# A change to a kernel

A Trainium2 kernel in raw Bass. Each change is traced through the code before it is run; then its result is given, and at the end why.

## The inputs

From the reference program:

~~~python
D_MODEL = 1024
BATCH = 1
SEQ = 512
DEPTH = 2
CTX_LEN = 256
GRID_W = 64
HEAD_DIM = 64
D_MIX = D_MODEL
GROUP_W = D_MIX // 4
Q_BLOCK = 128
ROPE_THETA = 10000.0
NORM_EPS = 1e-6
D_FF = 2816
MLA_HEADS = 4
MLA_Q_RANK = 256
MLA_KV_RANK = 128
MLA_NOPE = 64
MLA_ROPE = 32
MLA_V = 64
RWKV_HEADS = 4
RWKV_N = 64
RWKV_W_LORA = 32
RWKV_A_LORA = 32
RWKV_G_LORA = 64
RWKV_LNX_EPS = 64e-5
NA_HEADS = 4
NA_WIN_R = 8
NA_WIN_C = 16
GQA_Q_HEADS = 4
GQA_KV_HEADS = 2
MLA_COLS = MLA_Q_RANK + MLA_KV_RANK + MLA_ROPE
RWKV_COLS = 3 * GROUP_W + 2 * RWKV_W_LORA + 2 * RWKV_A_LORA + RWKV_G_LORA
NA_COLS = 3 * GROUP_W
GQA_COLS = (GQA_Q_HEADS + 2 * GQA_KV_HEADS) * HEAD_DIM
N_IN_COLS = MLA_COLS + RWKV_COLS + NA_COLS + GQA_COLS
MIX_SPLITS = [MLA_COLS, MLA_COLS + RWKV_COLS, MLA_COLS + RWKV_COLS + NA_COLS]
kernel_name = 'hybrid_parallel_group_diffusion_trunk'
~~~

The reference program's inputs, by name, type and shape:

~~~text
x: float32 [1, 512, 1024]
c: float32 [1, 1024]
ctx: float32 [1, 256, 1024]
c_ctx: float32 [1024]
w_mod: float32 [2, 1024, 9216]
b_mod: float32 [2, 9216]
norm_ffn1: float32 [2, 1024]
ffn1_w_gu: float32 [2, 1024, 5632]
ffn1_w_down: float32 [2, 2816, 1024]
norm_mix: float32 [2, 1024]
w_in: float32 [2, 1024, 2656]
w_out: float32 [2, 1024, 1024]
mla_q_norm: float32 [2, 256]
mla_kv_norm: float32 [2, 128]
mla_w_uq: float32 [2, 256, 384]
mla_w_ukv: float32 [2, 128, 512]
mla_qn: float32 [2, 96]
mla_kn: float32 [2, 96]
rwkv_shift: float32 [2, 2, 960]
rwkv_w0: float32 [2, 2, 256]
rwkv_w2: float32 [2, 2, 32, 256]
rwkv_a0: float32 [2, 2, 256]
rwkv_a2: float32 [2, 2, 32, 256]
rwkv_g2: float32 [2, 64, 256]
rwkv_k_k: float32 [2, 256]
rwkv_k_a: float32 [2, 256]
rwkv_r_k: float32 [2, 4, 64]
rwkv_lnx_g: float32 [2, 256]
rwkv_lnx_b: float32 [2, 256]
na_qn: float32 [2, 64]
na_kn: float32 [2, 64]
na_rpb: float32 [2, 4, 15, 31]
gqa_qn: float32 [2, 64]
gqa_kn: float32 [2, 64]
norm_ffn2: float32 [2, 1024]
ffn2_w_gu: float32 [2, 1024, 5632]
ffn2_w_down: float32 [2, 2816, 1024]
~~~

## The kernel

This version passes the check below. Parts that the changes do not touch are left out, as marked.

~~~python
from contextlib import ExitStack
import numpy as np
import concourse.bass as bass
from concourse import mybir
F32 = mybir.dt.float32
F32R = mybir.dt.float32r
ACT = mybir.ActivationFunctionType
ALU = mybir.AluOpType
AXX = mybir.AxisListType.X
P = 128
D_MODEL, SEQ, CTX, DEPTH, D_FF = 1024, 512, 256, 2, 2816
GRID_W, HEAD = 64, 64
KD = D_MODEL // P
NT = SEQ + CTX
LAT, CTXT = slice(0, SEQ), slice(SEQ, NT)
NF = D_FF // P
NFH = NF // 2
# ... lines 18 to 26 left out
U_QC, U_KV, U_KR, U_RW, U_WA, U_GD, U_NQ, U_NK, U_GQ, U_GK = 0, 2, 3, 4, 10, 11, 12, 14, 16, 18
U_TILES = 19
COLS = {}
# ... lines 30 to 33 left out
    COLS[_name] = (_n, _n + _w)
    _n += _w
NCOL = _n
CONSTS = ["ident", "ones", "ones64", "rot_g", "rot_m", "sel_kr", "ident2"]
class Signal:
    def __init__(self, sem, first=0):
        self.sem, self.base = sem, first
    def at(self, n):
        return self.base + n
    def phase_end(self, n):
        self.base += n
def build_trunk(nc, A, stop=None):
    with ExitStack() as ctx:
        start = (nc.sbuf_base + 63) // 64 * 64
        R_H = start
        R_N = R_H + KD * NT * 4
        R_G = R_N + 2 * KD * NT * 4
        R_W = R_G + 2 * NFH * NT * 4
        R_T = R_W + 6 * NFH * P * 4
        arena_size = nc.sbuf_usable_end - start
        ctx.enter_context(nc.sbuf_tensor("arena", [P, (arena_size - 64) // 4], F32))
        place = {"T": R_T}
        def at(name, shape, off, dt=F32):
            return nc.alloc_sbuf_tensor_at(name, shape, dt, offset=off)
        def tmp(name, shape, dt=F32):
            n = 4 * int(np.prod(shape[1:]))
            t = at(name, shape, place["T"], dt)
            place["T"] += (n + 31) // 32 * 32
            assert place["T"] <= start + arena_size, (name, place["T"])
            return t
        TOK = NT * 4
# ... lines 65 to 80 left out
        K_ = {n: const[:, i, :] for i, n in enumerate(CONSTS)}
        cols_all = tmp("cols", [P, DEPTH, NCOL])
        mod_all = tmp("mod", [P, DEPTH, 2, N_MOD])
        cols, mod = [cols_all[:, i, :] for i in range(DEPTH)], [mod_all[:, i, :, :] for i in range(DEPTH)]
        moda = tmp("moda", [P, 2, KD])
# ... lines 86 to 91 stand in the diff
        silu_g = tmp("silu_g", [P, NT])
# ... lines 93 to 101 stand in the diff
        def sem(name, first=0):
            return Signal(ctx.enter_context(nc.semaphore(name)), first)
# ... lines 104 to 108 left out
        setup_loaded = sem("setup_loaded")
        cond_step, cond_ready = sem("cond_step"), sem("cond_ready")
# ... lines 111 to 116 stand in the diff
                                                               sem("hn_hi_ready"), sem("hn_lo_ready"))
        moda_ready = sem("moda_ready")
# ... lines 119 to 124 left out
        def col(name, j=0, rows=slice(0, P)):
            a = COLS[name][0] + j
            return cols_all[rows, layer[0], a:a + 1]
# ... lines 128 to 147 left out
        def product(pe, s, kt, out, mov_hi, mov_lo, nt, tile_ready=None):
            spans = [(0, 512), (512, NT)] if nt == NT else [(0, 512)]
            for k in range(kt):
                if tile_ready is not None:
                    pe.wait_ge(tile_ready.sem, tile_ready.at(k + 1))
                for w, m in ((w_hi[s], mov_hi), (w_hi[s], mov_lo), (w_lo[s], mov_hi)):
                    for a, b in spans:
                        mm = pe.matmul(out[:, a:b], w[:, k, :], m[:, k, a:b],
# ... lines 156 to 166 stand in the diff
                dve.tensor_tensor(mod[l][:, w, j0:j1],
                                  ps[:, bank, 2 * j0:2 * j1].rearrange("p (j w) -> p w j", w=2)[:, w, :],
                                  cols[l][:, a + j0:a + j1], ALU.add).then_inc(mod_ready.sem, 1)
            n += 2
            dve.wait_ge(mod_ready.sem, mod_ready.at(n))
            for part in (2, 8):
                b0, b1 = max(j0, part * KD), min(j1, (part + 1) * KD)
                if b0 < b1:
                    v = mod[l][:, :, b0:b1]
                    dve.tensor_scalar(v, v, 0.5, None, ALU.mult).then_inc(mod_ready.sem, 1)
# ... lines 177 to 183 stand in the diff
                @block.sync
                def _(sp):
                    sp.dma_start(c_raw[:, :], A["cT"]).then_inc(setup_loaded.sem, 16)
                    sp.dma_start(cols_all[:, :, :], A["cols"]).then_inc(setup_loaded.sem, 16)
                    for i, (a, b) in enumerate(FIRST_LOADS):
                        sp.dma_start(w_mod_first[:, a:b, :],
                                     A["wmod"][0, a:b].rearrange("j p n -> p j n")).then_inc(mod_loaded[i].sem, 16)
                    sp.wait_ge(setup_loaded.sem, 80)
                @block.gpsimd
                def _(pool):
                    for x in lo_ready + block_done + evacuated + [silu_ready, glu_ready]:
                        pool.sem_inc(x.sem, 1)
                    pool.sem_inc(mod_used.sem, MOD_SLOTS)
                    pool.wait_ge(setup_loaded.sem, 80)
                    pool.tensor_tensor(sum_sq[:, :], h[:, 0, :], h[:, 0, :], ALU.mult).then_inc(sq_summed.sem, 1)
                    for k in range(1, KD):
                        pool.tensor_tensor(h_sq[:, :], h[:, k, :], h[:, k, :], ALU.mult).then_inc(h_squared.sem, 1)
                        pool.wait_ge(h_squared.sem, k)
                        pool.wait_ge(sq_summed.sem, k)
                        pool.tensor_tensor(sum_sq[:, :], sum_sq[:, :], h_sq[:, :], ALU.add).then_inc(sq_summed.sem, 1)
                        if k < KD - 1:
                            pool.wait_ge(sq_summed.sem, k + 1)
                @block.scalar
                def _(act):
                    act.dma_start(h[:, :, :], A["xT"]).then_inc(setup_loaded.sem, 16)
                    act.dma_start(const[:, :, :], A["consts"]).then_inc(setup_loaded.sem, 16)
                    act.dma_start(small[:, :], A["small"]).then_inc(setup_loaded.sem, 16)
                    act.wait_ge(setup_loaded.sem, 80)
                    act.activation(cond[:, 0, :], c_raw[:, :], ACT.Tanh, scale=0.5).then_inc(cond_step.sem, 1)
                @block.vector
                def _(dve):
                    dve.wait_ge(cond_step.sem, 1)
                    dve.scalar_tensor_tensor(out=cond[:, 1, :], in0=cond[:, 0, :], scalar=1.0, in1=c_raw[:, :],
# ... lines 217 to 233 stand in the diff
            for i in range(MOD_SLOTS):
                mod_loaded[i].phase_end(16)
        def norm_act(act, nt, between):
# ... lines 237 to 243 left out
            for k in range(KD):
                act.wait_ge(moded_ready.sem, moded_ready.at(k + 1))
                act.activation(hn_hi[:, k, 0:nt], moded[:, k % 2, 0:nt], ACT.Copy).then_inc(hn_hi_ready.sem, 1)
# ... lines 247 to 257 left out
        def square_residual(pool, s, tile, n, summed, first=False):
# ... lines 259 to 276 left out
        def norm_dve(dve, nt, gain, part, between):
# ... lines 278 to 285 left out
            def lo(k):
# ... lines 287 to 316 left out
        def ffn(l, which, nt, mod_plan=None, more=True):
            part = 0 if which == 0 else 6
            gain = "n1" if which == 0 else "n2"
            PER_HALF = NFH + KD // 2
# ... lines 321 to 326 stand in the diff
                uses.append([n + NFH * (i < steps[hf]) + (i < extra[hf]) for i, n in enumerate(uses[-1])])
            def mod_load(sp, slot, column, done):
                sp.wait_ge(mod_used.sem, done)
                sp.dma_start(w_mod[slot][:, :], A["wmod"][ml, column]).then_inc(mod_loaded[slot].sem, 16)
            with nc.Block() as block:
# ... lines 332 to 348 left out
                def _(pool):
                    norm_pool(pool, nt)
                    if more:
                        square_residuals(pool, KD // 2)
                @block.scalar
                def _(act):
                    norm_act(act, nt, lambda: [split_hi(act, s, KD, 0) for s in range(2)])
                    def gate_up(i, half, last):
                        b0 = half * PER_HALF
                        nk = NFH if last else KD
                        split_hi(act, 0, nk, i + (b0 + 1))
                        act.wait_ge(silu_ready.sem, i + silu_ready.at(half * NFH))
                        act.activation(tanh_g[:, 0:nt], ps_slot[0][:, 0:nt], ACT.Tanh,
                                       scale=0.5).then_inc(tanh_ready.sem, 1)
                        split_hi(act, 1, nk, i + (b0 + 1))
                        act.wait_ge(glu_ready.sem, i + glu_ready.at(half * NFH + 1))
                        act.activation(g_hi[:, bass.ds(i, 1), 0:nt].rearrange("p a t -> p (a t)"), glu[:, 0:nt],
                                       ACT.Copy).then_inc(g_hi_ready.sem, 1)
# ... lines 367 to 381 left out
                def _(dve):
                    norm_dve(dve, nt, gain, part, lambda: [split_lo(dve, s, KD, 0) for s in range(2)])
# ... lines 384 to 389 stand in the diff
                                                 in1=ps_slot[0][:, 0:nt], op0=ALU.add,
                                                 op1=ALU.mult).then_inc(silu_ready.sem, 1)
                        split_lo(dve, 1, nk, i + (b0 + 1))
                        dve.wait_ge(silu_ready.sem, i + silu_ready.at(half * NFH + 1))
# ... lines 394 to 396 left out
                        dve.wait_ge(g_hi_ready.sem, i + g_hi_ready.at(half * NFH + 1))
# ... lines 398 to 403 stand in the diff
                            if not last:
                                split_lo(dve, s, NFH, i + (done + 1))
                            elif half == 0:
                                split_lo(dve, s, KD, PER_HALF)
                            add_residual(dve, s, i * 2 + s, nt, part + 2, i + block_done[s].at(done + 1))
                    for half in range(2):
                        with dve.Fori(0, NFH - 1) as i:
# ... lines 411 to 417 stand in the diff
                        down(KD // 2 - 1, half, True)
# ... lines 419 to 428 stand in the diff
                        product(pe, 0, KD, ps_slot[0], hn_hi, hn_lo, nt, hn_lo_ready if first else None)
# ... lines 430 to 437 stand in the diff
                            for s in range(2):
# ... lines 439 to 453 stand in the diff
                                pe.wait_ge(lo_ready[s].sem, i + lo_ready[s].at(b0 + NFH + 1))
                                pe.wait_ge(evacuated[s].sem, i + evacuated[s].at(half * KD // 2))
                                product(pe, s, NFH, ps_slot[s], g_hi, g_lo, nt)
            norm_end()
            stream_end(2 * PER_HALF)
            for x in (tanh_ready, silu_ready, glu_ready, g_hi_ready, g_lo_ready):
                x.phase_end(NF)
            for s in range(2):
                evacuated[s].phase_end(KD)
# ... lines 463 to 468 stand in the diff
        def in_proj(l):
# ... lines 470 to 473 left out
                def _(sp):
                    with sp.Fori(0, pairs) as i:
                        for s in range(2):
                            load_block(sp, s, A["win"][l, i * 2 + s], KD, i)
                @block.gpsimd
                def _(pool):
                    norm_pool(pool, NT)
# ... lines 481 to 503 left out
                def _(dve):
                    norm_dve(dve, NT, "nm", 3, lambda: [split_lo(dve, s, KD, 0) for s in range(2)])
                    with dve.Fori(1, pairs) as i:
                        for s in range(2):
                            split_lo(dve, s, KD, i)
# ... lines 509 to 543 left out
                def _(sp):
                    with sp.Fori(0, pairs) as i:
                        for s in range(2):
                            load_block(sp, s, A["wout"][l, i * 2 + s], KD, i)
                @block.gpsimd
                def _(pool):
                    square_residuals(pool, 0)
                @block.scalar
                def _(act):
                    with act.Fori(0, pairs) as i:
                        for s in range(2):
                            split_hi(act, s, KD, i)
                @block.vector
                def _(dve):
                    for s in range(2):
                        split_lo(dve, s, KD, 0)
                    def step(i, last):
                        for s in range(2):
                            if not last:
                                split_lo(dve, s, KD, i + 1)
                            add_residual(dve, s, i * 2 + s, nt, 5, i + block_done[s].at(1))
                    with dve.Fori(0, pairs - 1) as i:
                        step(i, False)
                    step(pairs - 1, True)
                @block.tensor
                def _(pe):
                    with pe.Fori(0, pairs) as i:
                        for s in range(2):
                            pe.wait_ge(lo_ready[s].sem, i + lo_ready[s].at(1))
                            pe.wait_ge(evacuated[s].sem, i + evacuated[s].at(0))
                            product(pe, s, KD, ps_slot[s], hn_hi, hn_lo, nt)
# ... lines 575 to 594 left out
        mix_loaded = sem("mix_loaded")
        hsq_ready, hms_ready, hln_done, hrstd_ready, hnorm_ready = (sem("hsq_ready"), sem("hms_ready"), sem("hln_done"),
                                                                    sem("hrstd_ready"), sem("hnorm_ready"))
        rot_ready, rot_c_ready, rot_s_ready, roped = sem("rot_ready"), sem("rot_c_ready"), sem("rot_s_ready"), sem("roped")
        proj_ready, proj_copied = sem("proj_ready"), sem("proj_copied")
        def head_norms():
# ... lines 601 to 611 left out
            first = len(out)
# ... lines 613 to 617 left out
        def qkv(l):
            units, first = head_norms()
            groups = (range(0, first), range(first, len(units)))
            roped_units = [n for n, x in enumerate(units) if x[6] is not None]
# ... lines 622 to 628 stand in the diff
                    sp.dma_start(w_mla[:, :], A["mla"][l]).then_inc(mix_loaded.sem, 16)
                    sp.dma_start(rope[:, :, :], A["rope"]).then_inc(mix_loaded.sem, 16)
                    sp.dma_start(bias[:, :, :], A["bias"][l]).then_inc(mix_loaded.sem, 16)
                    sp.wait_ge(mix_loaded.sem, mix_loaded.at(48))
                @block.scalar
                def _(act):
# ... lines 635 to 654 left out
                    for gi, g in enumerate(groups):
# ... lines 656 to 658 left out
                                rstd_of(n - 1)
                        rstd_of(g[-1])
# ... lines 661 to 666 stand in the diff
                                else:
                                    act.activation(v_mla[:, 3 * (m - 8):3 * (m - 7), :].rearrange("p a b -> p (a b)"),
                                                   ps_proj, ACT.Copy).then_inc(proj_copied.sem, 1)
                            act.wait_ge(proj_copied.sem, proj_copied.at(N_PROJ))
                @block.tensor
                def _(pe):
# ... lines 673 to 684 left out
                    def rotate(n):
# ... lines 686 to 690 left out
                        if r >= 2:
                            pe.wait_ge(rot_s_ready.sem, rot_s_ready.at(r - 1))
                        pe.matmul(ps[0:rows.stop, 4 + r % 2, :], rotm, tiles[0][:, LAT], start=True,
                                  stop=True).then_inc(rot_ready.sem, 1)
                    def projections():
                        pe.wait_ge(mix_loaded.sem, mix_loaded.at(48))
# ... lines 697 to 704 stand in the diff
                                    out = ps_proj[0:MLA_D, a:e]
                                    if m < 4:
# ... lines 707 to 720 left out
                    for gi, g in enumerate(groups):
                        for n in g:
                            sums(n)
                            if n > g[0]:
                                rotate(n - 1)
# ... lines 726 to 731 stand in the diff
                    for n in roped_units:
                        r = rope_no[n]
                        tiles, rows, tab = units[n][0], units[n][1], units[n][6]
                        pool.wait_ge(hnorm_ready.sem, hnorm_ready.at(n + 1))
                        if r >= 2:
                            pool.wait_ge(roped.sem, roped.at(r - 1))
                        pool.tensor_tensor(rot_c[rows, r % 2, :], tiles[0][:, LAT], rope[rows, tab, :],
                                           ALU.mult).then_inc(rot_c_ready.sem, 1)
                @block.vector
                def _(dve):
                    dve.wait_ge(mix_loaded.sem, mix_loaded.at(48))
# ... lines 743 to 749 left out
                    def apply_rope(n):
# ... lines 751 to 761 left out
                        dve.tensor_tensor(tiles[0][:, LAT], rot_c[rows, r % 2, :], rot_s[rows, :],
                                          ALU.add).then_inc(roped.sem, 1)
# ... lines 764 to 770 left out
            for x, n in ((mix_loaded, 48), (hsq_ready, sq_no[NU]), (hms_ready, sq_no[NU]), (hln_done, NU),
                         (hrstd_ready, NU), (hnorm_ready, NU), (rot_ready, NR), (rot_c_ready, NR), (rot_s_ready, NR),
                         (roped, NR), (proj_ready, N_PROJ), (proj_copied, N_PROJ)):
                x.phase_end(n)
        scores_ready, biased, max_ready, exp_ready = sem("scores_ready"), sem("scores_biased"), sem("max_ready"), sem("exp_ready")
# ... lines 776 to 781 stand in the diff
            N = len(units)
            ps_s = [psf[:, 0:NT], psf[:, 1024:1024 + NT]]
            ps_t = psf[:, 2048:2048 + NT]
# ... lines 785 to 808 left out
            with nc.Block() as block:
# ... lines 810 to 857 left out
                def _(act):
                    for n in range(N + 3):
# ... lines 860 to 867 left out
                        if 1 <= n <= N:
# ... lines 869 to 873 left out
                            act.activation(probs_t[:, m % 2, k0:NT], ps_t[:, k0:NT], ACT.Copy).then_inc(probs_t_ready.sem, 1)
                        if group_end(n - 3):
                            m = n - 3
                            t, qt = MIX_TILE[units[m][0]], units[m][1]
                            act.wait_ge(o_turned.sem, o_turned.at(m // 4 + 1))
# ... lines 879 to 886 stand in the diff
                            k0, _ = keys(n)
                            dve.wait_ge(scores_ready.sem, scores_ready.at(n + 1))
                            if has_bias(n):
                                b0 = (7 - 2 * qt - 1) * GRID_W
                                dve.tensor_tensor(ps_s[n % 2][:, LAT], ps_s[n % 2][:, LAT], bias[:, hd, b0:b0 + SEQ],
                                                  ALU.add).then_inc(biased.sem, 1)
# ... lines 893 to 909 left out
                        if group_end(n - 3):
                            m = n - 3
                            t, qt = MIX_TILE[units[m][0]], units[m][1]
                            dve.wait_ge(mix_hi_ready.sem, mix_hi_ready.at(m // 4 + 1))
                            dve.tensor_tensor(hn_lo[:, t:t + 2, qt * P:(qt + 1) * P],
                                              ps[:, 6 + m % 2, P:3 * P].rearrange("p (a b) -> p a b", b=P),
                                              hn_hi[:, t:t + 2, qt * P:(qt + 1) * P].bitcast(F32),
# ... lines 917 to 923 stand in the diff
        masks = tmp("masks", [P, 2, N_MASK, P])
        scan_ones = tmp("scan_ones", [P, NT])
        kk_n = tmp("kk_n", [P, 2, NT])
        lora = tmp("lora", [P, 512])
        decay_diag = tmp("decay_diag", [P, NCH, CH])
# ... lines 929 to 935 stand in the diff
        xt_inv = at("xt_inv", [P, UNITS, P], R_G + 2 * TOK)
        ar = at("ar", [P, NTT, 2, P], R_G + 12 * TOK)
# ... lines 938 to 950 left out
        v_rw = at("v_rw", [P, NTT, P], R_W + 10 * TOK)
        y_sum = [at(f"y_sum{i}", [P, NT], R_N + (2 + i) * TOK) for i in range(2)]
# ... lines 953 to 960 stand in the diff
        wkv_scores, wkv_masked = sem("wkv_scores"), sem("wkv_masked")
# ... lines 962 to 968 left out
        def rwkv(l, nt):
            ROUNDS = [(hp, d) for hp in range(2) for d in range(2)]
            SEGS = (LAT, CTXT)
            K_OF, R_OF, V_OF = U_RW + 2, U_RW, U_RW + 4
            slots = [psf[:, i * 1024:i * 1024 + NT] for i in range(4)]
# ... lines 974 to 981 left out
            with nc.Block() as block:
                @block.sync
                def _(sp):
                    sp.dma_start(lora[:, :], A["lora"][l]).then_inc(mix_loaded.sem, 16)
                    sp.dma_start(scan_ones[:, :], A["scan"]).then_inc(mix_loaded.sem, 16)
                    sp.dma_start(masks[:, :, :, :], A["masks"]).then_inc(mix_loaded.sem, 16)
                    sp.wait_ge(mix_loaded.sem, mix_loaded.at(48))
                @block.scalar
                def _(act):
                    own = [0]
                    def link(ins):
# ... lines 993 to 1002 stand in the diff
                    for hp in range(2):
                        act.wait_ge(kk_raw.sem, kk_raw.at(hp + 1))
# ... lines 1005 to 1010 left out
                    for r, (hp, d) in enumerate(ROUNDS):
# ... lines 1012 to 1025 left out
                        for i in range(4):
                            act.wait_ge(nat_turned.sem, nat_turned.at(4 * r + i + 1))
                            src = slots[2 + i % 2]
                            if i == 0:
                                dst = a_mv[:, :, 0:64]
                                src = src.rearrange("p (a b) -> p a b", b=64)
# ... lines 1032 to 1056 left out
                def _(pe):
# ... lines 1058 to 1065 left out
                    for r, (hp, d) in enumerate(ROUNDS):
# ... lines 1067 to 1075 left out
                        for i in range(4):
                            if i >= 2:
                                pe.wait_ge(nat_copied.sem, nat_copied.at(4 * r + i - 1))
                            for tt in range(NTT):
                                t = slice(tt * P, (tt + 1) * P)
                                src = (ar[:, tt, 0, :], bk_end[:, 0, t], bk_end[:, 1, t], u[:, V_OF + hp, t])[i]
# ... lines 1082 to 1187 left out
                def _(dve):
                    own = [0]
                    def link(ins):
# ... lines 1191 to 1222 stand in the diff
                    dve.wait_ge(tanh_done.sem, tanh_done.at(1))
                    dve.tensor_scalar(u[0:64, U_GD, :], u[0:64, U_GD, :], 0.5, 0.5, ALU.mult,
                                      ALU.add).then_inc(tanh_done.sem, 1)
# ... lines 1226 to 1228 left out
                    dve.wait_ge(mix_loaded.sem, mix_loaded.at(48))
# ... lines 1230 to 1323 left out
                    for hp in range(2):
# ... lines 1325 to 1327 left out
                        dve.scalar_tensor_tensor(out=f[0][:, :], in0=slots[0], scalar=-1.0 / HEAD, in1=y_sum[hp][:, :],
                                                 op0=ALU.mult, op1=ALU.add).then_inc(fin_v.sem, 1)
# ... lines 1330 to 1338 left out
                        dve.tensor_tensor(f[0][:, :], f[0][:, :], slots[3], ALU.mult).then_inc(fin_v.sem, 1)
                        dve.wait_ge(fin_a.sem, fin_a.at(3 * hp + 3))
                        dve.tensor_tensor(hn_lo[:, 2 + hp, 0:nt], f[0][:, 0:nt], hn_hi[:, 2 + hp, 0:nt].bitcast(F32),
# ... lines 1342 to 1348 stand in the diff
                         (lx_masked, 4 * GROUPS * (LEVELS - 1)), (step_ready, 4 * GROUPS * (LEVELS - 1)),
                         (x_ready, 4 * GROUPS * LEVELS), (mv_ready, 4), (mv_copied, 4), (w_ready, 4), (w_copied, 4),
# ... lines 1351 to 1354 left out
        own_v = [0]
        def store():
            with nc.Block() as block:
                @block.sync
                def _(sp):
                    sp.dma_start(A["yT"], h[:, :, LAT]).then_inc(stored.sem, 16)
                    sp.wait_ge(stored.sem, 16)
        setup()
        for l in range(DEPTH):
# ... lines 1364 to 1370 stand in the diff
            if stop == "in":
                break
            qkv(l)
            if stop == "qkv":
                break
            attention(l, SEQ if last else NT)
            if stop == "attn":
                break
            rwkv(l, SEQ if last else NT)
            if stop == "rwkv":
                break
            out_proj(l, SEQ if last else NT)
            ffn(l, 1, SEQ if last else NT, None if last else (l + 1, 0, (3, 3), (3, 3)), more=not last)
        dbg = [n for n in A if n.startswith("dbg_")]
        if dbg:
            loc = locals()
            with nc.Block() as block:
                @block.sync
                def _(sp):
                    for n in dbg:
                        t = loc[n[4:]]
                        v = t[tuple(slice(0, x) for x in t.shape)]
                        v = v.bitcast(F32) if n.endswith(("hi", "lo")) else v
                        if stop == "attn" and n[4:6] == "hn":
                            sp.dma_start(A[n][:, 0:2], v[:, 0:2]).then_inc(setup_loaded.sem, 16)
                            v = v[:, 4:8]
                            sp.dma_start(A[n][:, 4:8], v).then_inc(setup_loaded.sem, 16)
                            continue
                        sp.dma_start(A[n], v).then_inc(setup_loaded.sem, 16)
                    sp.wait_ge(setup_loaded.sem, setup_loaded.at(16 * (len(dbg) + (sum("hn" in d for d in dbg) if stop == "attn" else 0))))
        store()
def tiles_of(w, rows=P):
    r, c = w.shape[-2:]
    w = w.reshape(w.shape[:-2] + (r // P, P, c // P, P))
# ... lines 1405 to 1418 left out
    A = {}
# ... lines 1420 to 1467 left out
def constants():
# ... lines 1469 to 1471 left out
    def rot(widths, offset=0):
        R = np.zeros((P, P))
        at = offset
        for w in widths:
            hf = w // 2
# ... lines 1477 to 1487 left out
    A = {"consts": np.ascontiguousarray(np.stack([mats[n] for n in CONSTS], 1))}
# ... lines 1489 to 1493 left out
    def table(axes):
        c, s = [], []
        for axis, w in axes:
            hf = w // 2
# ... lines 1498 to 1514 left out
        before = (i[:, None] < i[None, :]) if d == 0 else (i[:, None] > i[None, :])
# ... lines 1516 to 1530 left out
    A = {n: nc.dram_tensor(n, a.shape, mybir.dt.from_np(a.dtype), kind="ExternalInput").ap()
         for n, a in arrays.items()}
# ... lines 1533 to 1537 left out
~~~

## The check

Each version is built for the chip and then run in the instruction-level simulator with its race detector on. The run must end, and the outputs must be finite and agree with the reference within bounds. A version can fail by a data race, a semaphore race, a deadlock, NaN or inf, wrong values, a read of memory that it has not written, or a refusal by the build. The simulator fills memory that was never written with NaN and refuses most reads of bytes that still belong to an earlier tile.

## Change 1, to the kernel above

~~~diff
--- before.py
+++ after.py
@@ -86,6 +86,7 @@
         small = tmp("small", [P, 16])
         c_raw = tmp("c_raw", [P, KD * 2])
         cond = tmp("cond", [P, 3, KD * 2])
+        keep = tmp("keep", [P, KD])
         T0 = place["T"]
         sum_sq = tmp("sum_sq", [P, NT])
         tanh_g = tmp("tanh_g", [P, NT])
@@ -93,9 +94,12 @@
         glu = tmp("glu", [P, NT])
         h_sq = tmp("h_sq", [P, NT])
         MOD_SLOTS = 3
+        mod_row = at("mod_row", [2, MOD_SLOTS * P], place["T"])
+        place["T"] += 4 * MOD_SLOTS * P
         w_mod = [tmp(f"w_mod{i}", [P, D_MODEL]) for i in range(MOD_SLOTS)]
-        MOD_FIRST = 17
+        MOD_FIRST = 16
         w_mod_first = at("w_mod_first", [P, MOD_FIRST, D_MODEL], R_N)
+        mod_row_first = at("mod_row_first", [2, MOD_FIRST * P], R_T - MOD_FIRST * P * 4)
         ps = ctx.enter_context(nc.psum_tensor("ps", [P, 8, 512], F32))
         psf = ps[:, :, :].rearrange("p a b -> p (a b)")
         ps_slot = [psf[:, 0:NT], psf[:, 1024:1024 + NT]]
@@ -111,6 +115,7 @@
         mod_ready = sem("mod_ready")
         mod_loaded = [sem(f"w_mod_loaded{i}") for i in range(MOD_SLOTS)]
         mod_used = sem("w_mod_used", MOD_SLOTS)
+        mod_copied, mod_turned = sem("mod_rows_copied"), sem("mod_rows_turned")
         sq_summed, h_squared = sem("h_sq_summed"), sem("h_squared")
         ms_ready, rstd_ready, ln_done = sem("ms_ready"), sem("rstd_ready"), sem("ln_done")
         scaled_ready, moded_ready, hn_hi_ready, hn_lo_ready = (sem("scaled_ready"), sem("moded_ready"),
@@ -156,11 +161,22 @@
                                        start=(k == 0 and w is w_hi[s] and m is mov_hi),
                                        stop=(k == kt - 1 and w is w_lo[s]))
             mm.then_inc(block_done[s].sem, 1)
-        def mod_product(pe, w, bank, j):
-            for k in range(KD):
-                mm = pe.matmul(ps[:, bank, bass.ds(j * 2, 2)], w[:, k * P:(k + 1) * P],
-                               cond[:, 2, 2 * k:2 * k + 2], start=(k == 0), stop=(k == KD - 1))
-            mm.then_inc(mod_used.sem, 1)
+        def mod_rows(pe, slots, use):
+            for m in range(slots):
+                pe.wait_ge(mod_loaded[m].sem, use(m) * 16 + mod_loaded[m].at(16))
+                for k in range(KD):
+                    mm = pe.matmul(ps[0:2, 4, m * P:(m + 1) * P], cond[:, 2, 2 * k:2 * k + 2],
+                                   w_mod[m][:, k * P:(k + 1) * P], start=(k == 0), stop=(k == KD - 1))
+                mm.then_inc(mod_used.sem, 1)
+        def mod_turn(pe, slots, bank, column, copied):
+            pe.wait_ge(mod_copied.sem, copied)
+            for m in range(slots):
+                mm = pe.matmul(ps[:, bank, bass.ds((column + m) * 2, 2)], mod_row[0:2, m * P:(m + 1) * P],
+                               K_["ident"][0:2, 0:2], start=True, stop=True)
+            mm.then_inc(mod_turned.sem, 1)
+        def mod_copy(dve, slots, ready):
+            dve.wait_ge(mod_used.sem, ready)
+            dve.tensor_copy(mod_row[:, 0:slots * P], ps[0:2, 4, 0:slots * P]).then_inc(mod_copied.sem, 1)
         def mod_finish(dve, l, bank, j0, j1, n):
             a = COLS["bmod"][0]
             for w in range(2):
@@ -177,7 +193,8 @@
                     n += 1
             dve.wait_ge(mod_ready.sem, mod_ready.at(n))
             return n
-        FIRST_LOADS = ((0, 6), (6, 12), (12, MOD_FIRST))
+        FIRST_GROUP = 4
+        FIRST_LOADS = ((0, 4), (4, 8), (8, MOD_FIRST))
         def setup():
             n_setup = [0]
             with nc.Block() as block:
@@ -217,17 +234,33 @@
                                              op0=ALU.add, op1=ALU.mult).then_inc(cond_ready.sem, 1)
                     dve.wait_ge(cond_ready.sem, 1)
                     dve.tensor_scalar(cond[:, 2, :], cond[:, 1, :], 0.5, None, ALU.mult).then_inc(cond_ready.sem, 1)
-                    dve.wait_ge(mod_used.sem, mod_used.at(MOD_FIRST))
+                    for g in range(MOD_FIRST // FIRST_GROUP):
+                        dve.wait_ge(mod_used.sem, mod_used.at((g + 1) * FIRST_GROUP))
+                        dve.tensor_copy(mod_row_first[:, g * 512:(g + 1) * 512], ps[0:2, g, :]).then_inc(mod_copied.sem, 1)
+                    dve.wait_ge(mod_turned.sem, MOD_FIRST // FIRST_GROUP)
                     n_setup[0] = mod_finish(dve, 0, 5, 0, MOD_FIRST, 0)
                 @block.tensor
                 def _(pe):
                     pe.wait_ge(cond_ready.sem, 2)
                     for i, (a, b) in enumerate(FIRST_LOADS):
                         pe.wait_ge(mod_loaded[i].sem, 16)
-                        for j in range(a, b):
-                            mod_product(pe, w_mod_first[:, j, :], 5, j)
+                        for j in range(a, b, FIRST_GROUP):
+                            for k in range(KD):
+                                mm = pe.matmul(ps[0:2, j // FIRST_GROUP, :], cond[:, 2, 2 * k:2 * k + 2],
+                                               w_mod_first[:, j:j + FIRST_GROUP, k * P:(k + 1) * P],
+                                               start=(k == 0), stop=(k == KD - 1))
+                            mm.then_inc(mod_used.sem, FIRST_GROUP)
+                    for j in range(MOD_FIRST):
+                        if j % FIRST_GROUP == 0:
+                            pe.wait_ge(mod_copied.sem, j // FIRST_GROUP + 1)
+                        mm = pe.matmul(ps[:, 5, 2 * j:2 * j + 2], mod_row_first[0:2, j * P:(j + 1) * P],
+                                       K_["ident"][0:2, 0:2], start=True, stop=True)
+                        if j % FIRST_GROUP == FIRST_GROUP - 1:
+                            mm.then_inc(mod_turned.sem, 1)
             setup_loaded.phase_end(80)
             mod_used.phase_end(MOD_FIRST)
+            mod_copied.phase_end(MOD_FIRST // FIRST_GROUP)
+            mod_turned.phase_end(MOD_FIRST // FIRST_GROUP)
             mod_ready.phase_end(n_setup[0])
             h_squared.phase_end(KD - 1)
             sq_summed.phase_end(KD)
@@ -321,6 +354,9 @@
             ml, mj0, steps, extra = mod_plan or (0, 0, (0, 0), (0, 0))
             mod_from = [mj0, mj0 + NFH * steps[0] + extra[0]]
             mod_upto = [mod_from[1], mod_from[1] + NFH * steps[1] + extra[1]]
+            turns = [0]
+            for hf in range(2):
+                turns.append(turns[-1] + (NFH if steps[hf] else 0) + (1 if extra[hf] else 0))
             n_mod = [0]
             uses = [[0] * MOD_SLOTS]
             for hf in range(2):
@@ -384,6 +420,7 @@
                     def gate_up(i, half, last):
                         b0 = half * PER_HALF
                         nk = NFH if last else KD
+                        r = steps[half]
                         split_lo(dve, 0, nk, i + (b0 + 1))
                         dve.wait_ge(tanh_ready.sem, i + tanh_ready.at(half * NFH + 1))
                         dve.scalar_tensor_tensor(out=silu_g[:, 0:nt], in0=tanh_g[:, 0:nt], scalar=1.0,
@@ -398,6 +435,8 @@
                         dve.tensor_tensor(g_lo[:, bass.ds(i, 1), 0:nt].rearrange("p a t -> p (a t)"), glu[:, 0:nt],
                                           g_hi[:, bass.ds(i, 1), 0:nt].rearrange("p a t -> p (a t)").bitcast(F32),
                                           ALU.subtract).then_inc(g_lo_ready.sem, 1)
+                        if r:
+                            mod_copy(dve, r, i * r + mod_used.at(mod_from[half] - mj0 + r))
                     def down(i, half, last):
                         done = half * PER_HALF + NFH
                         for s in range(2):
@@ -411,7 +450,9 @@
                             gate_up(i, half, False)
                         gate_up(NFH - 1, half, True)
                         if mod_upto[half] > mod_from[half]:
-                            dve.wait_ge(mod_used.sem, mod_used.at(mod_upto[half] - mj0))
+                            if extra[half]:
+                                mod_copy(dve, extra[half], mod_used.at(mod_upto[half] - mj0))
+                            dve.wait_ge(mod_turned.sem, mod_turned.at(turns[half + 1]))
                             n_mod[0] = mod_finish(dve, ml, 6 + half, mod_from[half], mod_upto[half], n_mod[0])
                         with dve.Fori(0, KD // 2 - 1) as i:
                             down(i, half, False)
@@ -419,10 +460,7 @@
                 @block.tensor
                 def _(pe):
                     norm_pe(pe, nt)
-                    def mod_step(i, half, slot, column, use):
-                        pe.wait_ge(mod_loaded[slot].sem, use * 16 + mod_loaded[slot].at(16))
-                        mod_product(pe, w_mod[slot], 6 + half, column)
-                    def gate_up(i, half, first=False):
+                    def gate_up(i, half, first=False, is_first=False):
                         b0 = half * PER_HALF
                         pe.wait_ge(lo_ready[0].sem, i + lo_ready[0].at(b0 + 1))
                         pe.wait_ge(silu_ready.sem, i + silu_ready.at(half * NFH))
@@ -430,8 +468,12 @@
                         pe.wait_ge(lo_ready[1].sem, i + lo_ready[1].at(b0 + 1))
                         pe.wait_ge(glu_ready.sem, i + glu_ready.at(half * NFH))
                         product(pe, 1, KD, ps_slot[1], hn_hi, hn_lo, nt)
-                        for m in range(steps[half]):
-                            mod_step(i, half, m, i * steps[half] + (mod_from[half] + m), i + uses[half][m])
+                        r = steps[half]
+                        if r:
+                            if not is_first:
+                                mod_turn(pe, r, 6 + half, i * r + (mod_from[half] - r),
+                                         i + mod_copied.at(turns[half]))
+                            mod_rows(pe, r, lambda m: i + uses[half][m])
                     for half in range(2):
                         b0 = half * PER_HALF
                         if half == 1:
@@ -439,15 +481,16 @@
                                 pe.wait_ge(evacuated[s].sem, evacuated[s].at(KD // 2))
                         if half == 0:
                             pe.wait_ge(rstd_ready.sem, rstd_ready.at(1))
-                            gate_up(0, 0, first=True)
-                            with pe.Fori(1, NFH) as i:
-                                gate_up(i, half)
-                        else:
-                            with pe.Fori(0, NFH) as i:
-                                gate_up(i, half)
-                        for m in range(extra[half]):
-                            mod_step(NFH, half, m, mod_from[half] + NFH * steps[half] + m,
-                                     uses[half][m] + NFH * (m < steps[half]))
+                        gate_up(0, half, first=(half == 0), is_first=True)
+                        with pe.Fori(1, NFH) as i:
+                            gate_up(i, half)
+                        if steps[half]:
+                            mod_turn(pe, steps[half], 6 + half, mod_from[half] + (NFH - 1) * steps[half],
+                                     mod_copied.at(turns[half] + NFH))
+                        if extra[half]:
+                            mod_rows(pe, extra[half], lambda m: uses[half][m] + NFH * (m < steps[half]))
+                            mod_turn(pe, extra[half], 6 + half, mod_from[half] + NFH * steps[half],
+                                     mod_copied.at(turns[half + 1]))
                         pe.wait_ge(g_lo_ready.sem, g_lo_ready.at((half + 1) * NFH))
                         with pe.Fori(0, KD // 2) as i:
                             for s in range(2):
@@ -463,6 +506,8 @@
             if more:
                 squares_end()
             mod_used.phase_end(mod_upto[1] - mj0)
+            mod_copied.phase_end(turns[2])
+            mod_turned.phase_end(turns[2])
             mod_ready.phase_end(n_mod[0])
             for i in range(MOD_SLOTS):
                 mod_loaded[i].phase_end(16 * uses[-1][i])
@@ -622,7 +667,8 @@
             rope_no = {n: r for r, n in enumerate(roped_units)}
             sq_no = [sum(len(x[0]) for x in units[:n]) for n in range(len(units) + 1)]
             N_PROJ = 10
-            ps_proj = psf[:, 3072:3072 + NT]
+            ps_projs = [psf[:, 3072:3072 + NT], psf[:, 2048:2048 + NT]]
+            group0_ropes = sum(n < first for n in roped_units)
             with nc.Block() as block:
                 @block.sync
                 def _(sp):
@@ -661,6 +707,7 @@
                         if gi == 0:
                             for m in range(N_PROJ):
                                 act.wait_ge(proj_ready.sem, proj_ready.at(m + 1))
+                                ps_proj = ps_projs[m % 2]
                                 if m < 8:
                                     dst = (q_mla[m] if m < 4 else k_mla[m - 4])[0:MLA_D, :]
                                     act.activation(dst, ps_proj[0:MLA_D, :], ACT.Copy).then_inc(proj_copied.sem, 1)
@@ -697,8 +744,11 @@
                         pe.wait_ge(hnorm_ready.sem, hnorm_ready.at(2))
                         W4 = 4 * MLA_D
                         for m in range(N_PROJ):
-                            if m >= 1:
-                                pe.wait_ge(proj_copied.sem, proj_copied.at(m))
+                            ps_proj = ps_projs[m % 2]
+                            if m >= 2:
+                                pe.wait_ge(proj_copied.sem, proj_copied.at(m - 1))
+                            elif m == 1:
+                                pe.wait_ge(rot_s_ready.sem, rot_s_ready.at(group0_ropes))
                             if m < 8:
                                 hd = m % 4
                                 for a, e in ((0, 512), (512, NT)):
@@ -726,6 +776,7 @@
                         rotate(g[-1])
                         if gi == 0:
                             projections()
+                            pe.wait_ge(proj_copied.sem, proj_copied.at(N_PROJ))
                 @block.gpsimd
                 def _(pool):
                     pool.wait_ge(mix_loaded.sem, mix_loaded.at(48))
@@ -776,6 +827,9 @@
         probs_turned, probs_t_ready, pv_ready = sem("probs_turned"), sem("probs_t_ready"), sem("pv_ready")
         sum_inverted, o_ready = sem("sum_inverted"), sem("o_ready")
         o_turned, mix_hi_ready, mix_lo_ready = sem("o_turned"), sem("mix_hi_ready"), sem("mix_lo_ready")
+        keep_ready, shift_step = sem("keep_ready"), sem("shift_step")
+        shift_prev, shift_next = [at(n, [P, NT], R_N + (2 + i) * TOK) for i, n in enumerate(("shift_prev", "shift_next"))]
+        SHIFTED = U_NQ - U_RW
         MIX_TILE = {"mla": 0, "na": 4, "gqa": 6}
         def attention(l, nt):
             units = [(m, qt, hd) for m in ("mla", "na", "gqa") for qt in range(nt // P) for hd in range(4)]
@@ -879,8 +933,33 @@
                             act.activation(hn_hi[:, t:t + 2, qt * P:(qt + 1) * P],
                                            ps[:, 6 + m % 2, P:3 * P].rearrange("p (a b) -> p a b", b=P),
                                            ACT.Copy).then_inc(mix_hi_ready.sem, 1)
+                @block.gpsimd
+                def _(pool):
+                    pool.wait_ge(keep_ready.sem, keep_ready.at(2))
+                    own = 0
+                    for n in range(SHIFTED):
+                        t = u[:, U_RW + n, :]
+                        wide = lambda c: c.broadcast_to([P, NT])
+                        pool.tensor_tensor(shift_prev[:, :], t, wide(col("mu0", n)), ALU.mult)
+                        pool.tensor_tensor(shift_next[:, :], t, wide(col("mu1", n)),
+                                           ALU.mult).then_inc(shift_step.sem, 1)
+                        pool.wait_ge(shift_step.sem, shift_step.at(own + 1))
+                        pool.tensor_tensor(t, t, wide(keep[:, n:n + 1]), ALU.mult).then_inc(shift_step.sem, 1)
+                        for i, (src, to, back) in enumerate(((shift_prev, 1, 0), (shift_next, 0, 1))):
+                            pool.wait_ge(shift_step.sem, shift_step.at(own + 2 + i))
+                            for x in (LAT, CTXT):
+                                o = t[:, x.start + to:x.stop - back]
+                                mm = pool.tensor_tensor(o, o, src[:, x.start + back:x.stop - to], ALU.add)
+                            mm.then_inc(shift_step.sem, 1)
+                        own += 4
+                        pool.wait_ge(shift_step.sem, shift_step.at(own))
                 @block.vector
                 def _(dve):
+                    a, b = COLS["mu0"]
+                    a1, b1 = COLS["mu1"]
+                    dve.tensor_tensor(keep[:, :], cols[l][:, a:b], cols[l][:, a1:b1], ALU.add).then_inc(keep_ready.sem, 1)
+                    dve.wait_ge(keep_ready.sem, keep_ready.at(1))
+                    dve.tensor_scalar(keep[:, :], keep[:, :], -1.0, 1.0, ALU.mult, ALU.add).then_inc(keep_ready.sem, 1)
                     for n in range(N + 3):
                         if n < N:
                             m, qt, hd = units[n]
@@ -917,7 +996,7 @@
                                               ALU.subtract).then_inc(mix_lo_ready.sem, 1)
             for x, n in ((scores_ready, N), (biased, biases[N]), (max_ready, N), (exp_ready, N), (probs_turned, N),
                          (probs_t_ready, N), (pv_ready, N), (sum_inverted, N), (o_ready, N), (o_turned, N // 4),
-                         (mix_hi_ready, N // 4), (mix_lo_ready, N // 4)):
+                         (mix_hi_ready, N // 4), (mix_lo_ready, N // 4), (keep_ready, 2), (shift_step, 4 * SHIFTED)):
                 x.phase_end(n)
         place["T"] = T0
         N_MASK = 11
@@ -929,7 +1008,6 @@
         state = tmp("state", [P, 2, CH])
         chunk_decay = tmp("chunk_decay", [P, NCH])
         half_bias = tmp("half_bias", [P, 8])
-        keep = tmp("keep", [P, 8])
         ka_rest = tmp("ka_rest", [P, 2])
         UNITS = 2 * NTT
         x_inv = at("x_inv", [P, UNITS, P], R_G)
@@ -953,8 +1031,7 @@
         kd_sum = [at(f"kd_sum{i}", [P, NT], R_N + (KD + 2 + i) * TOK) for i in range(2)]
         v_step = sem("vector_step")
         a_step = sem("scalar_step")
-        shifted, shift_copied, tanh_done, kk_raw, kk_ready = (sem("shifted"), sem("shift_copied"), sem("tanh_done"),
-                                                              sem("kk_raw"), sem("kk_ready"))
+        tanh_done, kk_raw = sem("tanh_done"), sem("kk_raw")
         sums_ready, rsq_ready = sem("head_sums_ready"), sem("head_rsqrt_ready")
         lora_ready, gate_tanh, exps_in, exps_out = sem("lora_ready"), sem("gate_tanh"), sem("exp_args"), sem("exp_done")
         features, nat_turned, nat_copied = sem("features"), sem("nat_turned"), sem("nat_copied")
@@ -993,10 +1070,6 @@
                         own[0] += 1
                         ins.then_inc(a_step.sem, 1)
                         act.wait_ge(a_step.sem, a_step.at(own[0]))
-                    for n in range(8):
-                        act.wait_ge(shifted.sem, shifted.at(n + 1))
-                        act.activation(u[:, U_RW + n, :], f[n % 2][:, :], ACT.Copy).then_inc(shift_copied.sem, 1)
-                    act.wait_ge(shift_copied.sem, shift_copied.at(8))
                     link(act.activation(u[0:64, U_WA, :], u[0:64, U_WA, :], ACT.Tanh))
                     act.activation(u[0:64, U_GD, :], u[0:64, U_GD, :], ACT.Tanh, scale=0.5).then_inc(tanh_done.sem, 1)
                     act.preload_act_table_set("natural_log_exp_and_others")
@@ -1191,32 +1264,10 @@
                         own[0] += 1
                         ins.then_inc(v_step.sem, 1)
                         dve.wait_ge(v_step.sem, v_step.at(own[0]))
-                    a, b = COLS["mu0"]
-                    a1, b1 = COLS["mu1"]
-                    link(dve.tensor_tensor(keep[:, :], cols[l][:, a:b], cols[l][:, a1:b1], ALU.add))
-                    link(dve.tensor_scalar(keep[:, :], keep[:, :], -1.0, 1.0, ALU.mult, ALU.add))
                     a, b = COLS["w0"][0], COLS["a0"][1]
                     link(dve.tensor_scalar(half_bias[:, :], cols[l][:, a:b], 0.5, None, ALU.mult))
                     a, b = COLS["ka"]
                     link(dve.tensor_scalar(ka_rest[:, :], cols[l][:, a:b], -1.0, 1.0, ALU.mult, ALU.add))
-                    for n in range(8):
-                        t, o = u[:, U_RW + n, :], f[n % 2]
-                        if n >= 2:
-                            dve.wait_ge(shift_copied.sem, shift_copied.at(n - 1))
-                        link(dve.tensor_scalar(o[:, :], t, keep[:, n:n + 1], None, ALU.mult))
-                        for s in SEGS:
-                            x = slice(s.start + 1, s.stop)
-                            y = slice(s.start, s.stop - 1)
-                            mm = dve.scalar_tensor_tensor(out=o[:, x], in0=t[:, y], scalar=col("mu0", n), in1=o[:, x],
-                                                          op0=ALU.mult, op1=ALU.add)
-                        link(mm)
-                        for s in SEGS:
-                            x = slice(s.start + 1, s.stop)
-                            y = slice(s.start, s.stop - 1)
-                            mm = dve.scalar_tensor_tensor(out=o[:, y], in0=t[:, x], scalar=col("mu1", n), in1=o[:, y],
-                                                          op0=ALU.mult, op1=ALU.add)
-                        mm.then_inc(shifted.sem, 1)
-                    dve.wait_ge(shift_copied.sem, shift_copied.at(8))
                     for hp in range(2):
                         dve.tensor_scalar(kk_n[:, hp, :], u[:, K_OF + hp, :], col("kk", hp), None,
                                           ALU.mult).then_inc(kk_raw.sem, 1)
@@ -1342,7 +1393,7 @@
                                           ALU.subtract).then_inc(fin_v.sem, 1)
                     own_v[0] = own[0]
             LINKS_A = 1 + 2 + 2
-            for x, n in ((mix_loaded, 48), (a_step, LINKS_A), (v_step, own_v[0]), (shifted, 8), (shift_copied, 8),
+            for x, n in ((mix_loaded, 48), (a_step, LINKS_A), (v_step, own_v[0]),
                          (tanh_done, 2), (kk_raw, 2), (rsq_ready, 4), (sums_ready, 2), (lora_ready, 8), (gate_tanh, 8),
                          (exps_in, 4), (exps_out, 20), (features, 4), (nat_turned, 16), (nat_copied, 16),
                          (wkv_scores, 4 * UNITS), (wkv_masked, 4 * UNITS), (lx_ready, 4 * GROUPS * LEVELS),
@@ -1364,7 +1415,7 @@
             last = l == DEPTH - 1
             layer[0] = l
             first = l == 0
-            ffn(l, 0, NT, (0, MOD_FIRST, (3, 2), (0, 0)) if first else None)
+            ffn(l, 0, NT, (0, MOD_FIRST, (3, 2), (1, 0)) if first else None)
             if stop == "ffn":
                 break
             in_proj(l)
~~~

### Trace

1. Hunks in order.
   - `keep` [P,8] moves ahead of `T0`. `mod_row` [2,384] is added, `MOD_FIRST` goes from 17 to 16, and `mod_row_first` [2,2048] is placed at the tail of the R_W region.
   - New semaphores `mod_copied` and `mod_turned` appear. `mod_product` becomes `mod_rows` (bank 4), `mod_copy` and `mod_turn`.
   - Setup: four-column groups into banks 0 to 3, copies, turns into bank 5. `mod_used` is now waited on per group.
   - ffn: `turns`, a DVE copy per step, PE turns one step late, and `extra` turns. The first plan becomes (3,2),(1,0).
   - qkv: two projection buffers, banks 6-7 and 4-5.
   - attention: the token shift runs on gpsimd, with `shift_prev`/`shift_next` at R_N + 2 and 3 TOK. rwkv loses the shift, `shifted`, `shift_copied` and `kk_ready`.

2. Space. `mod_row` adds 1536 bytes to the ffn scratch. The total cannot be formed, because lines 65 to 80 and `NCOL` are left out. `w_mod_first` needs 16*4096 = 65536 bytes from R_N, inside the 49152 + 67584 bytes before R_W. `mod_row_first` takes the last 8192 bytes before R_T, so the two do not meet.

3. Setup arithmetic. Stationary `cond[:, 2, 2k:2k+2]` and moving [P,4,128] give a [2,512] output, which is one full bank. The turn multiplies `mod_row_first[0:2, 128]` transposed by a 2x2 identity and gives [128,2] in columns 2j and 2j+1. `mod_finish` reads "(j w)", so the layout agrees. Copies number 4 and turns 4; `mod_copied` waits run 1 to 4, and the `mod_turned` wait is 4. The constants arrive before `cond_ready` reaches 2, since act waits `setup_loaded` 80.

4. Who increments `mod_used` in setup? Pool executes `pool.sem_inc(mod_used.sem, MOD_SLOTS)`, a +3. PE executes `mm.then_inc(mod_used.sem, FIRST_GROUP)`, +4, four times. PE is gated by `cond_ready` (act, then DVE) and `mod_loaded` (DMA). None of these passes through pool, so pool's +3 is unordered against PE's increments.

5. What does DVE wait for? `mod_used.at((g + 1) * FIRST_GROUP)` with base 3 gives 7, 11, 15, 19. The total is 3 + 16 = 19.
   - For g = 0, 7 is met by pool plus group 0 (3+4), or by groups 0 and 1 without pool (8).
   - For g = 1, 11 is met by pool plus two groups, or by three groups (12).
   - For g = 2, 15 is met by pool plus three groups, or by four groups (16).
   - Only 19 needs every increment.

   The old line waited once for `mod_used.at(MOD_FIRST)` = 3 + 17 = 20, the complete sum, which only one set can reach. The three earlier waits can now be met by different increments.

6. Does that corrupt data? Either set for wait 7 contains group 0, and likewise for the later ones, so the bank read is always finished. The values hold, but the semaphore is ambiguous: two unordered producers and a partial threshold. No printed line orders pool's `sem_inc` before PE's first group. The +4 on a compute instruction also departs from the Trainium skill's overview, where compute semaphores increment by 1; whether the builder minds is not shown.

7. ffn counts, first plan: `mod_from` = [16, 50], `mod_upto` = [50, 72], `turns` = [0, 12, 23]. Half 0: the turn at i = 1 writes column 3 + 16 - 3 = 16 and waits copy 1; i = 10 writes 43 and waits copy 10. The closing turn writes 16 + 30 = 46 and waits 11; the extra writes 49 and waits 12. `uses` run [0,0,0], [12,11,11], [23,22,11], which sum to 56 = 72 - 16. The counts agree.

8. Can PE overwrite bank 4 while DVE copies it? `mod_rows` of step i follows `mod_turn`, which waits for copy i-1. At the start of half 1 the previous half's last turn already waited for every copy. Can DVE overwrite `mod_row` during a turn? Copy i waits for rows i, which PE issues after turn i-1, and the skill's TensorE page says matmuls complete in program order. Both questions close.

9. Deadlock in ffn? DVE's copy i-1 comes after `g_lo` of i-1 and needs rows i-1, issued by PE before step i. PE's products for step i need the `split_lo`, `silu_ready` and `glu_ready` that DVE gives before that copy. No cycle follows. The sp loader's `done` values are left out.

10. Modulation coverage: the first norm needs parts 0 and 1, columns 0 to 15, all in `MOD_FIRST` = 16. Gate part 2 is columns 16 to 23, finished by half 0's `mod_finish` before `down` on DVE.

11. qkv. Odd projections use banks 4 and 5, where `rotate` writes. At m = 1 PE waits `rot_s_ready.at(group0_ropes)`, so DVE has read group 0's rotations. At m = 2 it waits copy 1, freeing banks 6-7. Before group 1 rotates, `pe.wait_ge(proj_copied.sem, proj_copied.at(N_PROJ))` closes the reuse. DVE's order at the group boundary is left out.

12. Attention shift. `SHIFTED` = 12 - 4 = 8. Per tile, increments come after `shift_next`, after the `keep` product and after each add pair: 4, so `own` steps by 4 and the phase end is 32. For "prev", t[start+1:stop] adds src[start:stop-1]; for "next" the reverse. Each add pair into `t` waits for the in-place update before it, and the two adds of a pair touch disjoint columns. `keep` is written twice on DVE, and pool waits for 2.

13. Buffers of the shift. R_N + 2 and 3 TOK sit under `hn_hi` tiles 2 and 3; attention writes pairs starting at 0, 4 and 6 only. Units 4 to 11 of `u` are outside the NA and GQA units. rwkv starts in a later block, so the removed `shift_copied` waits are covered by the block end. Other tenants of R_N in left-out lines are unseen.

14. Weighing. The shift, the turns and the projection buffers close on the printed lines. The open fault is in setup, the first block: `mod_used` waits 7, 11 and 15 can each be satisfied by different sets of increments from pool and PE. It does not depend on left-out lines and would be met before everything else. The remaining doubt is whether the detector objects when the data read is safe either way. The forecast is a semaphore race.

Verdict before the run: it fails with a semaphore race (chance of passing: 42 in 100).

### Result

The version failed with a semaphore race.

~~~text
SemaphoreRace: DVE (I-215) waits for semaphore $117 w_mod_used >= 7, which can be met by Pool (I-164) (incremented it to 3), PE (I-238) (incremented it to 7) and also by PE (I-238) (incremented it to 7), PE (I-247) (incremented it to 11): on hardware the wait may pass after either.
~~~

## Trying a fix

Steps 4 and 5 found it: Pool's unordered +3 on `w_mod_used` lets DVE's wait for 7 pass on Pool and PE I-238, or on I-238 and I-247. PE must wait for base 3 before its first increment, which settles 7, 11 and 15 together.

~~~diff
--- before.py
+++ after.py
@@ -243,4 +243,5 @@
                 def _(pe):
                     pe.wait_ge(cond_ready.sem, 2)
+                    pe.wait_ge(mod_used.sem, mod_used.at(0))
                     for i, (a, b) in enumerate(FIRST_LOADS):
                         pe.wait_ge(mod_loaded[i].sem, 16)
~~~

`mod_used.at(0)` is 3 in setup, and only Pool can bring the count there, because every PE increment follows the new wait. Each group's +4 then comes after Pool's +3 and after the earlier groups, so 7, 11, 15 and 19 each have one set. Pool increments before any wait of its own, so no deadlock follows, and no count or space changes. The remaining risk is a fault later on, in the ffn turns, the projections or the shift, that this one hid. Chance of passing: 73 in 100.

The patched version passed the check.

The pass confirms that ordering PE's increments behind Pool's credit ends the race, and that no later fault shows in the check; the patched version was not run on a chip. It cures the fault and keeps every part of the change, and PE's first group now also depends on Pool's credit, given before Pool's first wait. "PE must wait" is too strong: PE issuing the credit itself, ahead of its first matmul, would also order the two (not run).

## Why change 1 failed

The rule comes from the message: a wait should not be satisfiable by different sets of increments. An increment that the wait does not count is safe when it is ordered after the wait, or after the increments that the wait counts; here the wait for 7 counts Pool's credit and group 0's increment, and group 1's increment was ordered neither after the wait nor after Pool's credit.

The kernel before the change had the same two producers in setup, but DVE waited there once, for `mod_used.at(MOD_FIRST)` = 3 + 17 = 20, the full sum.

On a chip, either set meeting the first wait includes group 0's increment, and the Trainium skill's TensorE page says matmuls complete in program order, so the bank copied is finished. For this wait only the checker objects (not run on a chip).

The trace in hindsight. The trace's forecast was right, and steps 4 and 5 decided it. Recounted: 3 + 4*4 = 19; old wait 20; `turns` [0, 12, 23]; uses 23 + 22 + 11 = 56 = 72 - 16; all agree.

The result settles step 14's doubt: the detector objects although the data read is safe. The patched version leaves the ffn turns, the projection buffers and the shift as the change wrote them, so its pass supports the closures of steps 7 to 13, including those that steps 9, 11 and 13 left open for unseen lines; the space that step 2 could not total fits as well. Step 6's open question on a compute increment of 4 is settled for the builder and the simulator, since the patched version keeps that increment; the chip remains not run.

To carry over. When a wait asks for less than the full count of a semaphore, as after one full-count wait is split, list every producer of it, initial credits included, and check that each increment that the wait does not count is ordered after the wait or after the increments that it counts.
